# Modulated transformer stack: window attention, gated convolution, pooling mixers and gated FFN

A Trainium2 kernel in raw Bass, and a series of changes to it. Each change is traced through the code, then its result is given.

The kernel runs a list of phases, each a matrix product whose units are taken two per trip, and SyncE, ScalarE, VectorE and PE each walk the same list with their own program. SyncE loads weights into `raw`, ScalarE and VectorE split them into `whi` and `wlo`, PE sums three products into `pair`, and the two elementwise engines drain the result. Modulation vectors are built alongside: `ada` on VectorE accumulates into `acc`, `reduce_ada` on PE turns `acc` into columns of the PSUM bank `adap`, and `take_mod` adds the bias and writes them to `modv`. After a phase for which `finals(ph)` holds, sums of squares, `root`, `reciprocal` and `norm` rebuild `hhi` and `hlo` for the next phase, through `hp` before a `pool` phase; the last norm writes `fin` instead. The indexing fixes `KT` at 8, `SEQ` at 256 with two streams and 12 modulation groups per layer; counting semaphores such as `h_done`, `lo_done`, `drained` and `ada_reduced` order everything.

## The inputs

The reference program's inputs, by name, type and shape:

~~~text
x: float32 [1, 256, 1024]
c: float32 [1, 1024]
ctx: float32 [1, 256, 1024]
c_ctx: float32 [1024]
adaln_w: float32 [4, 1024, 6144]
adaln_b: float32 [4, 6144]
norm_mix_g: float32 [4, 1024]
norm_ffn_g: float32 [4, 1024]
ffn_w1: float32 [4, 1024, 2816]
ffn_w3: float32 [4, 1024, 2816]
ffn_w2: float32 [4, 2816, 1024]
na_w_qkv: float32 [2, 1024, 3072]
na_w_o: float32 [2, 1024, 1024]
na_rpb: float32 [2, 16, 15, 31]
sc_w_in: float32 [1, 1024, 3072]
sc_conv_w: float32 [1, 3, 1024]
sc_w_out: float32 [1, 1024, 1024]
pool_w: float32 [1, 4, 256, 256]
pool_scale: float32 [1, 1024]
final_g: float32 [1024]
~~~

## The kernel

This version passes the check below. Parts that the changes do not touch are left out, as marked.

~~~python
from contextlib import ExitStack
from typing import NamedTuple
import numpy as np
import concourse.bass as bass
from concourse import mybir
F32 = mybir.dt.float32
F32R = mybir.dt.float32r
ALU = mybir.AluOpType
ACT = mybir.ActivationFunctionType
AXX = mybir.AxisListType.X
P = 128
EPS = 1e-6
GRID_W = 64
WIN_W = 16
CONV_W = 3
POOL_WINDOWS = (2, 4, 8, 16)
N_MOD = 6
BIG = 3.0e38
UC = 256
AC = 512
PAD = 8
class Phase(NamedTuple):
# ... lines 23 to 35 left out
def sections(ph):
    total = ph.units // 2
    cuts = sorted({0, min(ph.ada_iters, total), total - 1, total})
    for a, b in zip(cuts, cuts[1:]):
        yield a, b - a, a < ph.ada_iters, a == total - 1
def iterate(eng, first, count, body):
    if count == 1:
        body(first)
    else:
        with eng.Fori(first, first + count) as i:
            body(i)
def plan(kt, ff_tiles, depth, n_tok, n_lat):
    phases = []
    counts = {"unit": 0, "ada": 0, "chunk": 0}
    groups = N_MOD * kt * P // AC
    def add(name, layer, units, slabs, tokens, ada_iters=0, ada_layer=0, ada_group=0, chunks=0, **kw):
        phases.append(Phase(name, layer, units, slabs, tokens, counts["unit"], ada_iters=ada_iters,
                            ada_layer=ada_layer, ada_group=ada_group, ada_unit0=counts["ada"],
                            chunk0=counts["chunk"], **kw))
        counts["unit"] += units
        counts["ada"] += 2 * ada_iters
        counts["chunk"] += chunks
    wide = kt * P // UC
    half = (ff_tiles // 2 + 1) // 2 * 2
    for layer in range(depth):
        kind = layer % 3
        last = layer == depth - 1
        tok = n_lat if last else n_tok
        own = 2 if layer == 0 else 0
        if kind == 0:
            add("k", layer, wide, kt, n_tok, fresh=True, ada_iters=own, ada_group=4)
            add("q", layer, wide, kt, tok, ada_iters=own, ada_group=6)
            add("v", layer, wide, kt, n_tok, ada_iters=own, ada_group=8)
            add("wo", layer, wide, kt, tok, ada_iters=own, ada_group=10)
        elif kind == 1:
            add("conv", layer, 2 * wide, kt, tok, fresh=True)
            add("gateb", layer, wide, kt, tok, chunks=wide)
            add("scout", layer, wide, kt, tok)
        else:
            add("pool", layer, len(POOL_WINDOWS), kt // len(POOL_WINDOWS), tok, chunks=wide)
        nxt = 0 if last else 1
        tiles = (half, ff_tiles - half)
        per = [nxt * tiles[0] // 2, nxt * 2]
        per.append(nxt * (groups - sum(per)))
        add("up", layer, tiles[0], kt, tok, per[0], layer + 1, 0, tiles[0] // 2, fresh=True)
        add("down", layer, 2 * wide, tiles[0] // 2, tok, per[1], layer + 1, per[0])
        add("up", layer, tiles[1], kt, tok, per[2], layer + 1, per[0] + per[1], tiles[1] // 2,
            tile0=tiles[0])
        add("down", layer, 2 * wide, tiles[1] // 2, tok, tile0=tiles[0])
    return phases
def build(nc, x, c, ctx, c_ctx, adaln_w, adaln_b, norm_mix_g, norm_ffn_g, ffn_w1, ffn_w3, ffn_w2,
          na_w_qkv, na_w_o, na_rpb, sc_w_in, sc_conv_w, sc_w_out, pool_w, pool_scale, final_g, out):
    _, SEQ, D = x.shape
    CTX = ctx.shape[1]
    DEPTH = adaln_w.shape[0]
    FF = ffn_w1.shape[2]
    HEADS, DR, DC = na_rpb.shape[1:]
    KT = D // P
    TOK = SEQ + CTX
    ROWS = SEQ // GRID_W
    HD = D // HEADS
    SCALE = float(HD) ** -0.5
    FT = FF // P
    NC = N_MOD * KT
    AG = AC // P
# ... lines 101 to 103 left out
    HALF = phases[[p.name for p in phases].index("up")].units
    place = [(nc.sbuf_base + 63) // 64 * 64]
    def at(name, shape, dt, offset):
        return nc.alloc_sbuf_tensor_at(name, [P] + shape, dt, offset=offset)
# ... lines 108 to 130 left out
    PW = SEQ + 2 * PAD
# ... lines 132 to 135 left out
    PG = 2 * D // AC
# ... lines 137 to 140 left out
    TR = 6
# ... lines 142 to 171 left out
    pair = [nc.alloc_psum_tensor(f"pair{p}", [P, 2, 512], F32) for p in range(2)]
    sbank = [pair[0][:, 0, :], pair[0][:, 1, :], pair[1][:, 0, :], pair[1][:, 1, :]]
    ptb = [nc.alloc_psum_tensor(f"ptb{p}", [P, 512], F32) for p in range(2)]
    adap = nc.alloc_psum_tensor("adap", [P, 512], F32)
    ssp = nc.alloc_psum_tensor("ssp", [P, 512], F32)
# ... lines 177 to 179 left out
    V_B = 0
    V_GM = DEPTH * NC
    V_GF = V_GM + DEPTH * KT
    V_CW = V_GF + DEPTH * KT
    V_PS = V_CW + CONV_W * KT
    V_FG = V_PS + KT
    V_C = V_FG + KT
    V_END = V_C + 2 * KT
# ... lines 188 to 204 left out
    def sem(name):
        return nc.alloc_semaphore(name)
# ... lines 207 to 232 left out
    def norm_tokens(r):
        return SEQ if r >= 2 * DEPTH - 1 else TOK
    ATT = [layer for layer in range(DEPTH) if layer % 3 == 0]
    JOBS = {layer: (2 * SEQ // P if layer == DEPTH - 1 else 2 * TOK // P) for layer in ATT}
    JBASE = {layer: sum(KT * JOBS[m] for m in ATT if m < layer) for layer in ATT}
# ... lines 238 to 240 left out
    def width(qt):
        return TOK if qt < SEQ // P else CTX
    def finals(ph):
        return ph.name in ("wo", "scout", "pool") or (ph.name == "down" and ph.tile0 > 0)
    def norm_of(ph):
        return 2 * ph.layer + (2 if ph.name == "down" else 1)
    def pair_base(r):
        return (KT // 2) * (r - 1)
    def streams(r):
        return norm_tokens(r) // SEQ
    def stream_base(r):
        return sum(streams(q) for q in range(r))
    def h_base(r):
        return KT * sum(streams(q) for q in range(r) if not pools(q))
    def pools(r):
        return r % 2 == 0 and (r // 2) % 3 == 2 and r < 2 * DEPTH
    def cols(s):
        return slice(s * SEQ, (s + 1) * SEQ)
# ... lines 259 to 295 left out
    with nc.Block() as block:
        @block.sync
        def _(sp):
            def load(ph, i, par):
                n = i * 2 + (ph.unit0 + par)
                if not (isinstance(i, int) and n < 2):
                    sp.wait_ge(lo_done, n - 1)
                sp.dma_start(raw[:, par, 0:ph.slabs, :], weight_src(ph, i, par)).then_inc(raw_in[par], 16)
            def load_ada(ph, i, par):
                a = i * 2 + (ph.ada_unit0 + par)
# ... lines 306 to 336 left out
                    def body(i):
                        for par in range(2):
                            if not last:
                                load(ph, i + 1, par)
                            elif nxt:
                                load(nxt, 0, par)
                            if ada:
                                load_ada(ph, i, par)
# ... lines 345 to 352 left out
        def _(pool):
# ... lines 354 to 389 left out
            def widest_sums():
                r = [q for q in range(2 * DEPTH) if pools(q)][0]
                pool.wait_ge(hh_done, KT * stream_base(r + 1))
                pool.wait_ge(pads_ready, 1)
                window_sums(len(POOL_WINDOWS) - 1, nc.gpsimd, link).then_inc(sums_ready, 1)
            for a, layer in enumerate(ATT):
                J, B = JOBS[layer], JBASE[layer]
                def masks(j, start):
                    for par in range(2):
# ... lines 399 to 403 left out
                        nc.gpsimd.tensor_tensor(
                            biasm[:, par, :, :].rearrange("p q (r c) -> p (q r) c", c=GRID_W),
                            braw[:, par, :, :].rearrange("p q (r c) -> p (q r) c", c=GRID_W),
                            wide_mask, ALU.add).then_inc(bias_ready, 1)
                masks(0, True)
                with pool.Fori(1, KT) as j:
# ... lines 410 to 413 left out
        def _(pe):
            mm, tp = nc.tensor.matmul, nc.tensor.transpose
            def reduce_ada(ph, i):
                a = i * 2 + (ph.ada_unit0 + 1)
                pe.wait_ge(ada_ops, a * 8 + 8)
                for s in range(2):
                    for t in range(AG):
                        col = (i + ph.ada_group) * AG + (s * NC + t)
                        ins = mm(adap[:, bass.ds(col, 1)], acc[:, s, t * P:(t + 1) * P], ones[:, 0:1],
                                 start=True, stop=True)
                ins.then_inc(ada_reduced, 1)
            def source(ph, kt, par, n):
                if ph.name == "down":
                    t = par * ph.slabs + kt
                    return uhi[:, t, n], ulo[:, t, n]
                if ph.name == "scout":
                    return yhi[:, kt, n], ylo[:, kt, n]
                return hhi[:, kt, n], hlo[:, kt, n]
            def slab_wait(ph, i, par, kt):
                if ph.name == "scout" and par == 0 and kt % 2 == 0:
                    pe.wait_ge(u_done, ph.chunk0 - KT // 2 + kt // 2 + 1)
                elif ph.name == "down" and (par * ph.slabs + kt) % 2 == 0 or ph.name == "down" and kt == 0:
                    chunks = (HALF if ph.tile0 == 0 else FT - HALF) // 2
                    pe.wait_ge(u_done, ph.chunk0 - chunks + (par * ph.slabs + kt) // 2 + 1)
            def ready(ph, i, par):
                n = i * 2 + (ph.unit0 + par)
                if ph.name == "pool":
                    pe.wait_ge(u_done, ph.chunk0 + 2 * i + par + 1)
                pe.wait_ge(lo_done, n + 1)
                if not (isinstance(i, int) and n < 2):
                    pe.wait_ge(drained[par], i + ph.unit0 // 2)
            def slab(ph, i, par, kt, n):
                for m in range(2):
                    ins = products(ph, i, par, kt, n, m, pair[par][:, m, n])
                return ins
            def products(ph, i, par, kt, n, m, o):
# ... lines 450 to 453 left out
                mm(o, whi[:, par, kt, w], b, start=False, stop=False)
                return mm(o, wlo[:, par, kt, w], a, start=False, stop=kt == ph.slabs - 1)
            def first_units(ph):
                r = 2 * ph.layer + (1 if ph.name == "up" else 0)
                for s in range(ph.tokens // SEQ):
                    for par in range(2):
                        if s == 0:
                            ready(ph, 0, par)
                        for kt in range(ph.slabs):
                            if par == 0:
                                pe.wait_ge(h_done, h_base(r) + s * KT + kt + 1)
                            ins = slab(ph, 0, par, kt, cols(s))
                        if s == ph.tokens // SEQ - 1:
                            ins.then_inc(pe_done, 1)
# ... lines 468 to 477 left out
            def unit(ph, i, par, start, reduced=None):
                ready(ph, i, par)
                out = pair[par]
                if ph.name == "v":
                    for tt in range(ph.tokens // P):
                        t = slice(tt * P, (tt + 1) * P)
                        o = out[:, tt // 2, tt % 2 * UC:(tt % 2 + 1) * UC]
                        for kt in range(ph.slabs):
                            mm(o, hhi[:, kt, t], whi[:, par, kt, :], start=kt == 0, stop=False)
                            mm(o, hlo[:, kt, t], whi[:, par, kt, :], start=False, stop=False)
                            ins = mm(o, hhi[:, kt, t], wlo[:, par, kt, :], start=False,
                                     stop=kt == ph.slabs - 1)
                        if reduced and tt == 0:
                            reduce_ada(*reduced)
                    ins.then_inc(pe_done, 1)
                    return
                for kt in range(ph.slabs):
                    if start:
                        slab_wait(ph, i, par, kt)
                    ins = slab(ph, i, par, kt, slice(0, ph.tokens))
                    if reduced and kt == ph.slabs // 2:
                        reduce_ada(*reduced)
                ins.then_inc(pe_done, 1)
            def keep_warm(count):
                for _ in range(count):
                    mm(ptb[1][:, 0:P], ident[:, :], ident[:, :], start=True, stop=True)
            def sum_squares(r, s):
                pe.wait_ge(acc_done, 7 * (r + 1))
                mm(ssb[s], ones[:, :], acc2[:, 0, cols(s)], start=True, stop=False)
                mm(ssb[s], ones[:, :], acc2[:, 1, cols(s)], start=False, stop=False)
                pe.wait_ge(sq_done, KT * r + (KT - 1 + s if streams(r) == 2 else KT))
                for m in range(2):
                    ins = mm(ssb[s], ones[:, :], sq[:, m, cols(s)], start=False, stop=m == 1)
                ins.then_inc(ss_done, 1)
            def attention(layer):
                J, B = JOBS[layer], JBASE[layer]
                NJ = J * KT
                last_v = [p for p in phases if p.name == "v" and p.layer == layer][0]
                uses = (last_v.unit0 + last_v.units) // 2
                keep_warm(6)
                pe.wait_ge(drained[0], uses)
                pe.wait_ge(drained[1], uses)
                def scores(t):
# ... lines 521 to 525 left out
                    mm(sbank[t % 4][:, TOK - w:TOK], qT[f, j, qt * P:(qt + 1) * P], kT[f, j, TOK - w:TOK],
                       start=True, stop=True).then_inc(s_done, 1)
                def turn(t):
                    _, qt = job(layer, t % J)
# ... lines 530 to 613 left out
            first_ada(3)
            pe.wait_ge(sd_done, 2)
            turn_ada(2)
            turn_ada(3)
            owed = None
            for ph in phases:
                if ph.name == "wo":
                    pe.wait_ge(ot_free, 2 * KT * (ATT.index(ph.layer) + 1))
                total = ph.units // 2
                cuts = sorted({0, 1, total - 1, total, min(ph.ada_iters + 1, total)})
                for first, end in zip(cuts, cuts[1:]):
                    def body(i):
                        if first == 0:
                            reduced = owed
                        else:
                            reduced = (ph, i - 1) if first <= ph.ada_iters else None
                        if ph.fresh and first == 0:
                            first_units(ph)
                            if reduced:
                                reduce_ada(*reduced)
                            return
                        unit(ph, i, 0, first == 0, reduced)
                        if finals(ph) and streams(norm_of(ph)) == 2 and end == total and end - first == 1:
                            last_unit(ph, i)
                        else:
                            unit(ph, i, 1, first == 0)
                    iterate(pe, first, end - first, body)
                owed = (ph, total - 1) if ph.ada_iters == total else None
                if owed and ph.name == "v":
                    reduce_ada(*owed)
                    owed = None
                if ph.name == "v":
                    attention(ph.layer)
                if finals(ph):
                    if streams(norm_of(ph)) == 1:
                        sum_squares(norm_of(ph), 0)
                    if norm_of(ph) < 2 * DEPTH:
                        keep_warm(12)
            for t in range(SEQ // P):
                for kt in range(KT):
                    if t == 0:
                        pe.wait_ge(t_done, KT * stream_base(2 * DEPTH) + kt + 1)
                    ins = tp(sbank[2 * t + kt // 4][:, kt % 4 * P:(kt % 4 + 1) * P],
                             fin[:, kt, t * P:(t + 1) * P], ident[:, :])
                ins.then_inc(fin_tr, 1)
        @block.scalar
        def _(act):
            go = nc.scalar.activation
            def split_hi(ph, i, par):
                n = i * 2 + (ph.unit0 + par)
                act.wait_ge(raw_in[par], (i + (ph.unit0 // 2 + 1)) * 16)
                if not (isinstance(i, int) and n < 2):
                    act.wait_ge(pe_done, n - 1)
                go(whi[:, par, 0:ph.slabs, :], raw[:, par, 0:ph.slabs, :], ACT.Copy).then_inc(hi_done, 1)
            def square(r, i, m, n):
                if not (isinstance(i, int) and i == 0):
                    act.wait_ge(acc_done, i * 2 + (7 * r + m))
                elif r:
                    act.wait_ge(ss_done, stream_base(r))
                go(sq[:, m, 0:n], xT[:, i * 2 + m, 0:n], ACT.Square).then_inc(sq_done, 1)
            def last_squares(r, s):
                act.wait_ge(acc_done, 7 * (r + 1))
                for m in range(2):
                    ins = go(sq[:, m, cols(s)], xT[:, KT - 2 + m, cols(s)], ACT.Square)
                    if m or streams(r) == 1:
                        ins.then_inc(sq_done, 1)
            def drain(ph, i, par):
# ... lines 681 to 696 left out
                elif ph.name == "v":
                    act.wait_ge(pe_done, nn + 1)
                    go(vt[:, :, bass.ds(u * UC, UC)],
                       pair[par][:, :, :].rearrange("p a (b c) -> p (a b) c", c=UC), ACT.Copy)\
                        .then_inc(drained[par], 1)
                elif ph.name == "up" and par == 0:
                    act.wait_ge(pe_done, nn + 1)
                    act.wait_ge(drained[1], i + ph.unit0 // 2)
                    go(gs[:, :, 0:n], src, ACT.Silu).then_inc(drained[par], 1)
                elif ph.name == "conv" and par == 0:
                    act.wait_ge(pe_done, nn + 1)
                    act.wait_ge(drained[1], i + ph.unit0 // 2)
# ... lines 709 to 711 left out
                go(dst, tb[:, :, 0:n], ACT.Copy).then_inc(uhi_done, 1)
            def pool_hi(g):
                chunk_hi(hhi[:, 2 * g:2 * g + 2, :], TOK, tb_ready, g + 1)
            def root(r, s):
                act.wait_ge(ss_done, stream_base(r) + s + 1)
                if r:
                    act.wait_ge(t_done, KT * stream_base(r))
                go(rstd[:, cols(s)], ssb[s], ACT.Sqrt, bias=epst[:, 0:1], scale=1.0 / D)\
                    .then_inc(sd_done, 1)
            def norm(r):
                layer, mix = r // 2, r % 2 == 0
                if r == 2 * DEPTH:
                    return
                for s in range(streams(r)):
                    for kt in range(KT):
                        p = s * KT + kt
                        act.wait_ge(t_done, KT * stream_base(r) + p + 1)
                        b0 = (0 if mix else 3) * KT + kt
                        dst = hp[:, 2 * kt + s, PAD:PAD + SEQ] if pools(r) else hhi[:, kt, cols(s)]
                        go(dst, tr[:, p % TR, :], ACT.Identity, bias=modv[:, layer % 2, s, b0:b0 + 1])\
                            .then_inc(hh_done, 1)
            def attention(layer):
                J, B = JOBS[layer], JBASE[layer]
                a = ATT.index(layer)
                def exps(j, idx, start):
                    _, qt = job(layer, idx)
                    w = width(qt)
                    t = j * J + (B + idx)
                    act.wait_ge(nm_done, t + 1)
                    if not (start and idx < 4):
                        act.wait_ge(tr_done, t - 3)
                    if not start:
                        act.wait_ge(o_done, t - J + 1)
                    go(prob[:, idx % 4, 0:w], sbank[idx % 4][:, TOK - w:TOK], ACT.Exp,
                       bias=nmx[:, idx:idx + 1], accum_out=rsum[:, idx:idx + 1]).then_inc(p_done, 1)
                def copy_turned(j, idx, start):
                    _, qt = job(layer, idx)
                    t = j * J + (B + idx)
                    act.wait_ge(tr_done, t + 1)
                    if not (start and idx < 2):
                        act.wait_ge(pv_done, t - 1)
                    go(ptsb[:, idx % 2, 0:width(qt)], ptb[idx % 2][:, 0:width(qt)], ACT.Copy)\
                        .then_inc(pt_done, 1)
                def out_hi(j):
                    n = J // 4 * P
                    for half in range(2):
                        act.wait_ge(ot_done, j * 2 + (2 * KT * a + half + 1))
                        go(hhi[:, j, half * n:(half + 1) * n], obank[half][:, 0:n], ACT.Copy)\
                            .then_inc(ot_hi, 1)
                def tile(j, start):
                    for idx in range(J):
                        exps(j, idx, start)
                        if idx:
                            copy_turned(j, idx - 1, start)
                        elif not start:
                            copy_turned(j - 1, J - 1, False)
                        if idx == 1 and not start:
                            out_hi(j - 1)
                tile(0, True)
                with act.Fori(1, KT) as j:
                    tile(j, False)
                copy_turned(KT - 1, J - 1, False)
                out_hi(KT - 1)
# ... lines 775 to 781 left out
            def copy_rows(g):
                act.wait_ge(apro_done, g + 1)
                if g >= 2:
                    act.wait_ge(arow_out, g - 1)
                go(arow[0:2, g % 2, :], ptb[g % 2][0:2, :], ACT.Copy).then_inc(arow_done, 1)
# ... lines 787 to 790 left out
                if kt == KT // 2:
                    copy_rows(0)
            for s in range(2):
                last_squares(0, s)
            copy_rows(1)
            split_hi(phases[0], 0, 0)
            copy_rows(2)
            root(0, 0)
            root(0, 1)
            split_hi(phases[0], 0, 1)
            copy_rows(3)
            norm(0)
            for k, ph in enumerate(phases):
                nxt = following.get(k)
                if finals(ph) or ph.name == "v":
                    go(preload[:, k:k + 1], epst[:, 0:1], ACT.Exp if ph.name == "v" else ACT.Sqrt)
                for first, count, ada, last in sections(ph):
                    def body(i):
                        for par in range(2):
                            drain(ph, i, par)
                            if not last:
                                split_hi(ph, i + 1, par)
                            elif nxt and not (finals(ph) and par == 1):
                                split_hi(nxt, 0, par)
                            if ph.name == "pool" and not last:
                                pool_hi(i * 2 + par + 2)
                            if ph.name == "up" and par == 1:
                                chunk_hi(uhi[:, bass.ds(i * 2, 2), 0:ph.tokens], ph.tokens,
                                         drained[1], i + (ph.unit0 // 2 + 1))
# ... lines 820 to 822 left out
                            if finals(ph):
                                if last and par == 1:
                                    continue
                                elif ph.name != "down":
                                    q = i * 2 + par
                                elif par == 1:
                                    q = i
                                else:
# ... lines 831 to 838 left out
                    attention(ph.layer)
                if finals(ph):
                    r = norm_of(ph)
                    for s in range(streams(r)):
                        if s == 0 and streams(r) == 2:
                            act.wait_ge(xt_done, pair_base(r + 1))
                        else:
                            act.wait_ge(drained[1], (ph.unit0 + ph.units) // 2)
                        last_squares(r, s)
                        if s == streams(r) - 1 and nxt:
                            split_hi(nxt, 0, 1)
                        root(r, s)
                    norm(r)
                    if pools(r):
                        for g in range(2):
                            pool_hi(g)
            for t in range(SEQ // P):
                act.wait_ge(fin_tr, t + 1)
                for b in range(2):
                    go(fout[:, t, b * 512:(b + 1) * 512], sbank[2 * t + b], ACT.Copy).then_inc(fin_ev, 1)
        @block.vector
        def _(dve):
# ... lines 861 to 866 left out
            def split_lo(ph, i, par):
                n = i * 2 + (ph.unit0 + par)
                dve.wait_ge(hi_done, n + 1)
                tt(wlo[:, par, 0:ph.slabs, :], raw[:, par, 0:ph.slabs, :],
                   whi[:, par, 0:ph.slabs, :].bitcast(F32), ALU.subtract).then_inc(lo_done, 1)
            def ada(ph, i, par):
                a = i * 2 + (ph.ada_unit0 + par)
                dve.wait_ge(ada_in[par], (i + (ph.ada_unit0 // 2 + 1)) * 16)
                if par == 0 and not (isinstance(i, int) and a < 2):
                    dve.wait_ge(ada_reduced, i + ph.ada_unit0 // 2)
                for k in range(4):
                    for s in range(2):
                        o = 2 * k + s
                        src = araw[:, par, k, :]
                        w = sc[:, 4 * par + k, s:s + 1]
                        if par == 0 and k == 0:
                            ins = ts(acc[:, s, :], src, w, None, ALU.mult)
                        else:
                            dve.wait_ge(ada_ops, a * 8 + (o - 1))
                            ins = stt(out=acc[:, s, :], in0=src, scalar=w, in1=acc[:, s, :],
                                      op0=ALU.mult, op1=ALU.add)
                        ins.then_inc(ada_ops, 1)
            def take_mod(layer, part0, part1, extra=None):
                c0, c1 = part0 * KT, part1 * KT
                for s in range(2):
                    ins = tt(modv[:, layer % 2, s, c0:c1], adap[:, s * NC + c0:s * NC + c1],
                             vecs[:, V_B + layer * NC + c0:V_B + layer * NC + c1], ALU.add)
                link(ins)
# ... lines 895 to 911 left out
            def last_residual(ph):
                part = 5 if ph.name == "down" else 2
                if ph.name == "down":
                    dve.wait_ge(drained[0], (ph.unit0 + ph.units) // 2)
                for s in range(2):
                    if s == 0:
                        dve.wait_ge(half_done, norm_of(ph))
                    else:
                        dve.wait_ge(pe_done, ph.unit0 + ph.units)
                    for m in range(2):
                        t = KT - 2 + m
                        c0 = part * KT + t
                        gate = pgate[:, s, t:t + 1] if ph.name == "pool" else modv[:, ph.layer % 2, s, c0:c0 + 1]
                        ins = stt(out=xT[:, t, cols(s)], in0=pair[1][:, s, cols(m)], scalar=gate,
                                  in1=xT[:, t, cols(s)], op0=ALU.mult, op1=ALU.add)
                    ins.then_inc(drained[1] if s else xt_done, 1)
            def add_squares(r, q, n):
                for m in range(2):
                    dve.wait_ge(sq_done, q * 2 + (KT * r + m + 1))
                    dve.wait_ge(acc_done, q * 2 + (7 * r + m + 1))
                    tt(acc2[:, m, 0:n], acc2[:, m, 0:n], sq[:, m, 0:n], ALU.add).then_inc(acc_done, 1)
            def start_squares(r):
                if r:
                    dve.wait_ge(ss_done, stream_base(r))
                nc.vector.memset(acc2[:, :, :], 0.0).then_inc(acc_done, 1)
            def scales(r):
                if r == 2 * DEPTH:
                    return
                layer, mix = r // 2, r % 2 == 0
                v0 = (V_GM if mix else V_GF) + layer * KT
                p0 = (1 if mix else 4) * KT
                for s in range(streams(r)):
                    ins = stt(out=moda[:, s, :], in0=modv[:, layer % 2, s, p0:p0 + KT], scalar=1.0,
                              in1=vecs[:, v0:v0 + KT], op0=ALU.add, op1=ALU.mult)
                link(ins)
            def reciprocal(r, s):
                dve.wait_ge(sd_done, stream_base(r) + s + 1)
                link(nc.vector.reciprocal(rstd[:, cols(s)], rstd[:, cols(s)]))
            def norm(r, nxt):
                layer, mix = r // 2, r % 2 == 0
                base = KT * stream_base(r)
                pieces = KT * streams(r)
                def scaled(p):
                    s, kt = p // KT, p % KT
                    if p >= TR and r < 2 * DEPTH:
                        if pools(r):
                            dve.wait_ge(hh_done, base + p - TR + 1)
                        else:
                            dve.wait_ge(h_done, h_base(r) + p - TR + 1)
                    final = r == 2 * DEPTH
                    stt(out=fin[:, kt, :] if final else tr[:, p % TR, :], in0=xT[:, kt, cols(s)],
                        scalar=vecs[:, V_FG + kt:V_FG + kt + 1] if final else moda[:, s, kt:kt + 1],
                        in1=rstd[:, cols(s)], op0=ALU.mult, op1=ALU.mult).then_inc(t_done, 1)
                def low(p):
                    s, kt = p // KT, p % KT
                    dve.wait_ge(hh_done, base + p + 1)
                    c0 = (0 if mix else 3) * KT + kt
                    stt(out=hlo[:, kt, cols(s)], in0=tr[:, p % TR, :],
                        scalar=modv[:, layer % 2, s, c0:c0 + 1],
                        in1=hhi[:, kt, cols(s)].bitcast(F32), op0=ALU.add, op1=ALU.subtract)\
                        .then_inc(h_done, 1)
                for p in range(pieces + 1):
                    if p < pieces and p != KT:
                        scaled(p)
                    if p and r < 2 * DEPTH and not pools(r):
                        low(p - 1)
                    if p == KT and nxt:
                        split_lo(nxt, 0, 1)
                    if p == KT and streams(r) == 2:
                        reciprocal(r, 1)
                        scaled(p)
                if pools(r):
                    dve.wait_ge(hh_done, base + pieces)
            def pooled_tiles(ph, g):
                win = POOL_WINDOWS[g]
                hw = win // 2
                if g == len(POOL_WINDOWS) - 1:
                    dve.wait_ge(sums_ready, 1)
                else:
                    link(window_sums(g, nc.vector, link))
                sums = pw[:, 2 if g == len(POOL_WINDOWS) - 1 else g % 2, g % 2, :, PAD:PAD + SEQ]
                for c0, n in ((0, hw), (SEQ - hw + 1, hw - 1)):
                    if n:
                        e0 = 0 if c0 == 0 else 2 * PAD - n
                        ins = tt(sums[:, :, c0:c0 + n], sums[:, :, c0:c0 + n],
                                 ratio[:, g, e0:e0 + n].unsqueeze(1).to_broadcast([P, 4, n]), ALU.mult)
                link(ins)
                dve.wait_ge(u_done, ph.chunk0 + g)
                stt(out=tb[:, :, :].rearrange("p m (s t) -> p (m s) t", s=2), in0=sums, scalar=1.0 / win,
                    in1=hp[:, 4 * g:4 * g + 4, PAD:PAD + SEQ], op0=ALU.mult, op1=ALU.subtract)\
                    .then_inc(tb_ready, 1)
                chunk_lo(ph.chunk0 + g, hhi[:, 2 * g:2 * g + 2, :], hlo[:, 2 * g:2 * g + 2, :], TOK)
            def attention(layer):
                J, B = JOBS[layer], JBASE[layer]
                a = ATT.index(layer)
                def maxima(j, idx):
                    p, qt = job(layer, idx)
                    t = j * J + (B + idx)
                    s = sbank[idx % 4]
                    dve.wait_ge(s_done, t + 1)
                    if width(qt) == TOK:
                        dve.wait_ge(bias_ready, j * 2 + (a * HEADS + p + 1))
                    ins = nc.vector.reduce_max(mx[:, 1, idx:idx + 1], s[:, SEQ:TOK], AXX)
                    if width(qt) == TOK:
                        ins = nc.vector.tensor_tensor_reduce(s[:, 0:SEQ], s[:, 0:SEQ], biasm[:, p, qt, :], 1.0,
                                                             -BIG, ALU.add, ALU.max, mx[:, 0, idx:idx + 1])
                    ins.then_inc(mx_done, 1)
                    dve.wait_ge(mx_done, t + 1)
                    if width(qt) == TOK:
                        ins = ts(nmx[:, idx:idx + 1], mx[:, 0, idx:idx + 1], mx[:, 1, idx:idx + 1], -1.0,
                                 ALU.max, ALU.mult)
                    else:
                        ins = ts(nmx[:, idx:idx + 1], mx[:, 1, idx:idx + 1], -1.0, None, ALU.mult)
                    ins.then_inc(nm_done, 1)
                def normalise(j, idx, start):
                    p, qt = job(layer, idx)
                    t = j * J + (B + idx)
                    dve.wait_ge(pv_done, t + 1)
                    nc.vector.reciprocal(rinv[:, idx:idx + 1], rsum[:, idx:idx + 1]).then_inc(ri_done, 1)
                    dve.wait_ge(ri_done, t + 1)
                    if idx == 0 and not start:
                        dve.wait_ge(ot_done, j * 2 + 2 * KT * a)
                    ts(otok[:, qt, p * HD:(p + 1) * HD], obank[idx % 2][:, 0:HD], rinv[:, idx:idx + 1], None,
                       ALU.mult).then_inc(o_done, 1)
                def out_lo(j):
                    n = J // 4 * P
                    for half in range(2):
                        dve.wait_ge(ot_hi, j * 2 + (2 * KT * a + half + 1))
                        c0 = half * n
                        tt(hlo[:, j, c0:c0 + n], obank[half][:, 0:n], hhi[:, j, c0:c0 + n].bitcast(F32),
                           ALU.subtract).then_inc(ot_free, 1)
                def tile(j, start):
                    for idx in range(J):
                        maxima(j, idx)
                        if idx == 3 and not start:
                            out_lo(j - 1)
                        if idx >= 3:
                            normalise(j, idx - 3, start)
                        elif not start:
                            normalise(j - 1, J - 3 + idx, False)
                tile(0, True)
                with dve.Fori(1, KT) as j:
                    tile(j, False)
                normalise(KT - 1, J - 3, False)
                normalise(KT - 1, J - 2, False)
                normalise(KT - 1, J - 1, False)
                out_lo(KT - 1)
# ... lines 1059 to 1102 left out
            for kt in range(KT):
                dve.wait_ge(xtr_done, kt + 1)
                nc.vector.tensor_copy(xT[:, kt, :], sbank[kt % 4]).then_inc(x_init, 1)
                if kt % 2 and kt < KT - 1:
                    add_squares(0, kt // 2, TOK)
            split_lo(phases[0], 0, 0)
            reciprocal(0, 0)
            dve.wait_ge(vecs_done, 1)
            dve.wait_ge(arow_out, PG)
            take_mod(0, 0, 2)
            scales(0)
            norm(0, phases[0])
            for k, ph in enumerate(phases):
                nxt = following.get(k)
                if finals(ph):
                    start_squares(norm_of(ph))
                split_last = finals(ph) and streams(norm_of(ph)) == 2
                if ph.name == "down" and ph.tile0 and ph.layer < DEPTH - 1:
                    dve.wait_ge(ada_reduced, ph.ada_unit0 // 2)
                    take_mod(ph.layer + 1, 0, N_MOD)
                for first, count, with_ada, last in sections(ph):
                    def body(i):
                        for par in range(2):
                            if with_ada and not (last and par == 1 and split_last):
                                ada(ph, i, par)
                            if last and par == 1 and split_last:
                                last_residual(ph)
                            else:
                                drain(ph, i, par)
                            if ph.name == "gateb":
                                q = i * 2 + par
                                t = bass.ds(q * 2, 2)
                            if not last:
                                split_lo(ph, i + 1, par)
                            elif nxt and not (finals(ph) and par == 1):
                                split_lo(nxt, 0, par)
                            if ph.name == "pool" and not last:
                                pooled_tiles(ph, i * 2 + par + 2)
                            if ph.name == "up" and par == 1:
                                t = bass.ds(i * 2, 2)
                                chunk_lo(i + ph.chunk0, uhi[:, t, 0:ph.tokens], ulo[:, t, 0:ph.tokens], ph.tokens)
                            if ph.name == "gateb":
                                chunk_lo(q + ph.chunk0, yhi[:, t, :], ylo[:, t, :], ph.tokens)
                            if finals(ph):
                                if ph.name != "down":
                                    if not (last and par == 1):
                                        add_squares(norm_of(ph), i * 2 + par, ph.tokens)
                                elif par == 1 and not last:
                                    add_squares(norm_of(ph), i, ph.tokens)
                    if ph.name == "up" and ph.layer == 0 and not ph.tile0 and last:
                        dve.wait_ge(ada_reduced, ph.ada_unit0 // 2 + ph.ada_iters - 1)
                        take_mod(0, 5, 6)
                    iterate(dve, first, count, body)
                if ph.name == "v":
                    if ph.ada_iters:
                        dve.wait_ge(ada_reduced, ph.ada_unit0 // 2 + ph.ada_iters)
                        take_mod(0, 2, 5)
                    attention(ph.layer)
                if finals(ph):
                    r = norm_of(ph)
                    pooled = pools(r)
                    if pooled:
                        nl = r // 2
                        for s in range(2):
                            ins = tt(pgate[:, s, :], modv[:, nl % 2, s, 2 * KT:3 * KT],
                                     vecs[:, V_PS:V_PS + KT], ALU.mult)
                        nc.vector.memset(hp[:, :, 0:PAD], 0.0)
                        nc.vector.memset(hp[:, :, PAD + SEQ:PW], 0.0).then_inc(pads_ready, 1)
                    scales(r)
                    reciprocal(r, 0)
                    norm(r, nxt)
                    if ph.ada_iters == ph.units // 2:
                        ada(ph, ph.ada_iters - 1, 1)
                    if pooled:
                        pooled_tiles(following[k], 0)
                        pooled_tiles(following[k], 1)
_INS = ["x", "c", "ctx", "c_ctx", "adaln_w", "adaln_b", "norm_mix_g", "norm_ffn_g", "ffn_w1", "ffn_w3",
        "ffn_w2", "na_w_qkv", "na_w_o", "na_rpb", "sc_w_in", "sc_conv_w", "sc_w_out", "pool_w",
        "pool_scale", "final_g"]
def kernel(**inputs):
    import numpy as _np
    import concourse.bacc as _bacc
# ... lines 1185 to 1188 left out
    for name in _INS:
        a = _np.ascontiguousarray(inputs[name])
        arrays[f"in_{name}_dram"] = a
        args.append(nc.dram_tensor(f"in_{name}_dram", a.shape, _mybir.dt.from_np(a.dtype), kind="ExternalInput").ap())
    shape = inputs["x"].shape
    args.append(nc.dram_tensor("out_0_dram", shape, _mybir.dt.float32, kind="ExternalOutput").ap())
# ... lines 1195 to 1198 left out
~~~

## The check

Each version is built for the chip and then run in the instruction-level simulator with its race detector on. The run must end, and the outputs must be finite and agree with the reference within bounds. A version can fail by a data race (a PSUM bank conflict among them), a semaphore race, a deadlock, NaN or inf, wrong values, a read of memory that it has not written, or a refusal by the build. The simulator fills memory that was never written with NaN and refuses most reads of bytes that still belong to an earlier tile.

## Change 1, to the kernel above

~~~diff
--- before.py
+++ after.py
@@ -1123,7 +1123,7 @@
                 for first, count, with_ada, last in sections(ph):
                     def body(i):
                         for par in range(2):
-                            if with_ada and not (last and par == 1 and split_last):
+                            if with_ada:
                                 ada(ph, i, par)
                             if last and par == 1 and split_last:
                                 last_residual(ph)
@@ -1149,9 +1149,6 @@
                                         add_squares(norm_of(ph), i * 2 + par, ph.tokens)
                                 elif par == 1 and not last:
                                     add_squares(norm_of(ph), i, ph.tokens)
-                    if ph.name == "up" and ph.layer == 0 and not ph.tile0 and last:
-                        dve.wait_ge(ada_reduced, ph.ada_unit0 // 2 + ph.ada_iters - 1)
-                        take_mod(0, 5, 6)
                     iterate(dve, first, count, body)
                 if ph.name == "v":
                     if ph.ada_iters:
@@ -1171,8 +1168,9 @@
                     scales(r)
                     reciprocal(r, 0)
                     norm(r, nxt)
-                    if ph.ada_iters == ph.units // 2:
-                        ada(ph, ph.ada_iters - 1, 1)
+                    if ph.name == "wo" and ph.ada_iters:
+                        dve.wait_ge(ada_reduced, ph.ada_unit0 // 2 + ph.ada_iters)
+                        take_mod(0, 5, 6)
                     if pooled:
                         pooled_tiles(following[k], 0)
                         pooled_tiles(following[k], 1)
~~~

The Vector engine now runs `wo`'s last `ada` inside the loop, before `last_residual`, and takes part 5 of `modv` right after `norm` of that phase instead of near the end of the first `up`. Two things are to be checked: whether PE can raise `ada_reduced` to the awaited count using only work issued before that wait, and whether `acc` is free when the earlier `ada` writes it.

In layer 0 `wo` has `ada_unit0` 12 and two ada trips, so Vector waits for `ada_reduced` 6 + 2 = 8. PE issues that eighth reduction behind `first_units` of `up`, which needs 16 `h_done` increments of this norm, `lo_done` for both first units of `up`, and `drained`. `norm`, both `split_lo` calls, the last `drain` and `last_residual` all stand ahead of the new wait. The reduction's own condition, `ada_ops` at 15 * 8 + 8 = 128, is met by the `ada` call now in the loop.

The trip's par 0 call overwrites `acc` after `ada_reduced` 1 + 6 = 7, when PE has read the previous sums. The par 1 call only adds to that `acc`, and PE reads it at 128. The next overwrite, in `up`, waits for 8.

`take_mod(0, 5, 6)` reads columns 40 to 47, and 88 to 95 for stream 1. PE's next `adap` write needs `ada_ops` 144, raised behind that read on a queue which the Trainium skill's page "TensorE: Matmul & The Clock Gate" calls strict FIFO.

Verdict: it passes the check.

Result: the version passed the check.

## Change 2, to the kernel above

This one passes the check and is taken as given; a later change starts from it.

~~~diff
--- before.py
+++ after.py
@@ -430,7 +430,9 @@
                     return yhi[:, kt, n], ylo[:, kt, n]
                 return hhi[:, kt, n], hlo[:, kt, n]
             def slab_wait(ph, i, par, kt):
-                if ph.name == "scout" and par == 0 and kt % 2 == 0:
+                if ph.name == "k" and par == 0 and kt == 0:
+                    pe.wait_ge(h_done, h_base(2 * ph.layer + 1))
+                elif ph.name == "scout" and par == 0 and kt % 2 == 0:
                     pe.wait_ge(u_done, ph.chunk0 - KT // 2 + kt // 2 + 1)
                 elif ph.name == "down" and (par * ph.slabs + kt) % 2 == 0 or ph.name == "down" and kt == 0:
                     chunks = (HALF if ph.tile0 == 0 else FT - HALF) // 2
~~~

## Change 3, on top of change 2

~~~diff
--- before.py
+++ after.py
@@ -497,7 +497,7 @@
                     if start:
                         slab_wait(ph, i, par, kt)
                     ins = slab(ph, i, par, kt, slice(0, ph.tokens))
-                    if reduced and kt == ph.slabs // 2:
+                    if reduced and kt == 1:
                         reduce_ada(*reduced)
                 ins.then_inc(pe_done, 1)
             def keep_warm(count):
~~~

In `unit`, the pending `reduce_ada` is issued after slab 1 instead of after the middle slab. Two things are to be checked: whether the `ada_ops` count awaited there is reached without the Vector engine needing the rest of that unit, and whether each phase that carries a pending reduction has a slab 1, so that `ada_reduced` is raised exactly once for it.

A reduction rides in `unit(ph, i, 0, first == 0, reduced)` and belongs to the trip before, or to the last trip of the phase before. `reduce_ada` waits for both `ada` calls of that trip. Vector issues the second of them ahead of the drain of that trip's par 1 unit, whose products PE has issued in full before entering this unit. The first waits for `ada_reduced` one reduction earlier, also issued. In `q`, the reduction carried from `k` needs `ada_ops` (2 + 1) * 8 + 8 = 32, all raised in `k`'s loop. Slabs 2 onward feed only this unit's `pe_done`, which no such call awaits.

`k`, `q`, `wo` and `up` have 8 slabs. The two `down` phases have `tiles[0] // 2` and `tiles[1] // 2`; with two of 12 groups in the first `down`, the two `up` phases need ten trips together, so `ff_tiles` is at least 20, `half` and `ff_tiles - half` are each at least 10, and each `down` has at least five slabs.

`kt == 1` therefore occurs once per call, and only the par 0 call receives `reduced`. `v` uses its `tt == 0` branch and `first_units` has its own call, both untouched.

Verdict: it passes the check.

Result: the version passed the check.

## Change 4, to the kernel above

~~~diff
--- before.py
+++ after.py
@@ -639,7 +639,9 @@
                             unit(ph, i, 1, first == 0)
                     iterate(pe, first, end - first, body)
                 owed = (ph, total - 1) if ph.ada_iters == total else None
-                if owed and ph.name == "v":
+                if owed and ph.name in ("v", "wo"):
+                    if ph.name == "wo":
+                        pe.wait_ge(sd_done, stream_base(2))
                     reduce_ada(*owed)
                     owed = None
                 if ph.name == "v":
~~~

The reduction still owed when `wo` ends is issued by PE directly after that phase, behind a wait on `sd_done`, instead of after the next phase's `first_units`. Two things are to be checked: whether `sd_done` can reach `stream_base(2)` from sums PE has already issued, and whether the deferred `ada` after `norm` can raise `ada_ops` while PE stands at `reduce_ada`.

`stream_base(2)` is 2 + 2 = 4: two increments from norm 0, then `root(1, 0)` and `root(1, 1)`. Those two wait for `ss_done` 3 and 4, which PE raises in `sum_squares`. With two streams the call after the loop is skipped, and `keep_warm` and `first_units` contain none, so both sums of norm 1 belong to `last_unit`, ahead of the new wait. On the scalar engine, `xt_done` and `drained[1]` come from `wo`'s residuals, and `split_hi(nxt, 0, 1)` needs `pe_done` 16, the units of `k` through `wo`. Nothing asks PE for more.

`reduce_ada` then waits for `ada_ops` 128, completed by the `ada` call behind `norm`. The `reciprocal` calls and that `norm` use `sd_done` 3 and 4, `hh_done`, `hi_done` and its own `h_done`; none of them depends on PE work after this point. The call runs and 128 is reached.

`owed = None` keeps `first_units` from being followed by a second reduction, so `ada_reduced` becomes 8 once. The `sd_done` wait also places the write to `adap` behind the `root` reads of `ssb` for norms 0 and 1, in whichever bank it lies.

Verdict: it passes the check.

Result: the version passed the check.

## Change 5, on top of change 1

~~~diff
--- before.py
+++ after.py
@@ -63,8 +63,8 @@
         tok = n_lat if last else n_tok
         own = 2 if layer == 0 else 0
         if kind == 0:
-            add("k", layer, wide, kt, n_tok, fresh=True, ada_iters=own, ada_group=4)
-            add("q", layer, wide, kt, tok, ada_iters=own, ada_group=6)
+            add("q", layer, wide, kt, tok, fresh=True, ada_iters=own, ada_group=4)
+            add("k", layer, wide, kt, n_tok, ada_iters=own, ada_group=6)
             add("v", layer, wide, kt, n_tok, ada_iters=own, ada_group=8)
             add("wo", layer, wide, kt, tok, ada_iters=own, ada_group=10)
         elif kind == 1:
@@ -430,7 +430,9 @@
                     return yhi[:, kt, n], ylo[:, kt, n]
                 return hhi[:, kt, n], hlo[:, kt, n]
             def slab_wait(ph, i, par, kt):
-                if ph.name == "scout" and par == 0 and kt % 2 == 0:
+                if ph.name == "k" and par == 0 and kt == 0:
+                    pe.wait_ge(h_done, h_base(2 * ph.layer + 1))
+                elif ph.name == "scout" and par == 0 and kt % 2 == 0:
                     pe.wait_ge(u_done, ph.chunk0 - KT // 2 + kt // 2 + 1)
                 elif ph.name == "down" and (par * ph.slabs + kt) % 2 == 0 or ph.name == "down" and kt == 0:
                     chunks = (HALF if ph.tile0 == 0 else FT - HALF) // 2
@@ -495,7 +497,7 @@
                     if start:
                         slab_wait(ph, i, par, kt)
                     ins = slab(ph, i, par, kt, slice(0, ph.tokens))
-                    if reduced and kt == ph.slabs // 2:
+                    if reduced and kt == 1:
                         reduce_ada(*reduced)
                 ins.then_inc(pe_done, 1)
             def keep_warm(count):
@@ -629,8 +631,6 @@
                             reduced = (ph, i - 1) if first <= ph.ada_iters else None
                         if ph.fresh and first == 0:
                             first_units(ph)
-                            if reduced:
-                                reduce_ada(*reduced)
                             return
                         unit(ph, i, 0, first == 0, reduced)
                         if finals(ph) and streams(norm_of(ph)) == 2 and end == total and end - first == 1:
@@ -639,7 +639,9 @@
                             unit(ph, i, 1, first == 0)
                     iterate(pe, first, end - first, body)
                 owed = (ph, total - 1) if ph.ada_iters == total else None
-                if owed and ph.name == "v":
+                if owed and ph.name in ("v", "wo"):
+                    if ph.name == "wo":
+                        pe.wait_ge(sd_done, stream_base(2))
                     reduce_ada(*owed)
                     owed = None
                 if ph.name == "v":
@@ -718,7 +720,7 @@
                     act.wait_ge(t_done, KT * stream_base(r))
                 go(rstd[:, cols(s)], ssb[s], ACT.Sqrt, bias=epst[:, 0:1], scale=1.0 / D)\
                     .then_inc(sd_done, 1)
-            def norm(r):
+            def norm(r, nxt):
                 layer, mix = r // 2, r % 2 == 0
                 if r == 2 * DEPTH:
                     return
@@ -730,6 +732,8 @@
                         dst = hp[:, 2 * kt + s, PAD:PAD + SEQ] if pools(r) else hhi[:, kt, cols(s)]
                         go(dst, tr[:, p % TR, :], ACT.Identity, bias=modv[:, layer % 2, s, b0:b0 + 1])\
                             .then_inc(hh_done, 1)
+                    if s == 0 and nxt:
+                        split_hi(nxt, 0, 1)
             def attention(layer):
                 J, B = JOBS[layer], JBASE[layer]
                 a = ATT.index(layer)
@@ -797,9 +801,8 @@
             copy_rows(2)
             root(0, 0)
             root(0, 1)
-            split_hi(phases[0], 0, 1)
             copy_rows(3)
-            norm(0)
+            norm(0, phases[0])
             for k, ph in enumerate(phases):
                 nxt = following.get(k)
                 if finals(ph) or ph.name == "v":
@@ -845,10 +848,8 @@
                         else:
                             act.wait_ge(drained[1], (ph.unit0 + ph.units) // 2)
                         last_squares(r, s)
-                        if s == streams(r) - 1 and nxt:
-                            split_hi(nxt, 0, 1)
                         root(r, s)
-                    norm(r)
+                    norm(r, nxt)
                     if pools(r):
                         for g in range(2):
                             pool_hi(g)
@@ -971,15 +972,14 @@
                         in1=hhi[:, kt, cols(s)].bitcast(F32), op0=ALU.add, op1=ALU.subtract)\
                         .then_inc(h_done, 1)
                 for p in range(pieces + 1):
-                    if p < pieces and p != KT:
-                        scaled(p)
-                    if p and r < 2 * DEPTH and not pools(r):
-                        low(p - 1)
                     if p == KT and nxt:
                         split_lo(nxt, 0, 1)
                     if p == KT and streams(r) == 2:
                         reciprocal(r, 1)
+                    if p < pieces:
                         scaled(p)
+                    if p and r < 2 * DEPTH and not pools(r):
+                        low(p - 1)
                 if pools(r):
                     dve.wait_ge(hh_done, base + pieces)
             def pooled_tiles(ph, g):
~~~

The change puts `q` before `k`, makes `k` wait on `h_done`, moves PE's `reduce_ada` calls, and reorders `split_hi`, `split_lo`, `scaled` and `low` around `norm`. Two things are to be checked: whether `k` reads `hhi` and `hlo` only after both streams are normalised when `q` covers one, and whether the waits on `hi_done`, `hh_done` and `t_done` form no cycle between the two `norm` functions.

`first_units` of `q` waits for eight `h_done` increments per stream it covers, so with `tok = n_lat` only stream 0 is awaited. `k` is no longer `fresh`: its first unit calls `slab_wait`, which waits for `h_base(2 * ph.layer + 1)`, that is `h_base(2 * ph.layer)` plus 8 * 2. `low` raises `h_done` once per piece behind that piece's `hh_done`, so 16 covers `hhi` and `hlo` of both streams. All 16 come from `norm`, ahead of `q`'s drains.

Counting from the start of a norm, the scalar engine does eight activations on `t_done` 1 to 8, then `split_hi`, then waits for `t_done` 9. Vector has issued `scaled(0)` to `scaled(7)` before `p == KT`, and its `low` calls so far need `hh_done` up to 7. There `split_lo` takes its `hi_done`, `reciprocal` its `sd_done`, and `scaled(8)`, needing `h_done` 3 of the 7 present, raises `t_done` 9. No circle forms.

`wo`'s reduction is issued after `sd_done` 4, its `ada` calls already run; `owed` is `None` at every `fresh` phase.

Verdict: it passes the check.

Result: the version passed the check.

## Change 6, on top of change 5

~~~diff
--- before.py
+++ after.py
@@ -1155,6 +1155,9 @@
                         dve.wait_ge(ada_reduced, ph.ada_unit0 // 2 + ph.ada_iters)
                         take_mod(0, 2, 5)
                     attention(ph.layer)
+                if ph.name == "wo" and ph.ada_iters:
+                    dve.wait_ge(ada_reduced, ph.ada_unit0 // 2 + ph.ada_iters)
+                    take_mod(0, 5, 6)
                 if finals(ph):
                     r = norm_of(ph)
                     pooled = pools(r)
@@ -1168,9 +1171,6 @@
                     scales(r)
                     reciprocal(r, 0)
                     norm(r, nxt)
-                    if ph.name == "wo" and ph.ada_iters:
-                        dve.wait_ge(ada_reduced, ph.ada_unit0 // 2 + ph.ada_iters)
-                        take_mod(0, 5, 6)
                     if pooled:
                         pooled_tiles(following[k], 0)
                         pooled_tiles(following[k], 1)
~~~

The Vector engine now waits on `ada_reduced` and takes part 5 of `modv` before `scales`, `reciprocal` and `norm` of `wo` instead of after them. Two things are to be checked: whether PE's wait on `sd_done` and its `reduce_ada` can finish without anything those three functions produce, and whether `take_mod` reads `adap` while no other engine is using that bank.

PE leaves `wo`'s loop, waits for `sd_done` 4 and issues `reduce_ada`. The third and fourth increments are `root(1, 0)` and `root(1, 1)`. They need `t_done` 16 from norm 0, `ss_done` 3 and 4, and squares that wait for `xt_done`, `drained[1]` and `acc_done` 14. Vector has raised its share of these in norm 0, `start_squares`, `add_squares`, `residual` and `last_residual`, all before the moved wait, and `split_hi(nxt, 0, 1)` now sits in the scalar `norm`, behind both roots. `ada_ops` 128 comes from the loop. So `ada_reduced` reaches 6 + 2 = 8 with no use of `scales`, `reciprocal` or `norm`.

At 8, PE's writes of the reduction are complete and `sd_done` 4 has already put both `root` reads behind it, whichever bank holds `ssb`. PE continues with `keep_warm` in `ptb[1]` and `first_units` in `pair`. Its next `adap` write is the first reduction of `up`, held by `ada_ops` 17 * 8 + 8 = 144, whose `ada` calls follow `take_mod` on Vector's strict FIFO queue.

The columns written to `modv`, 40 to 47, are not those of parts 3 and 4 that this norm reads.

Verdict: it passes the check.

Result: the version passed the check.

## Change 7, to the kernel above

~~~diff
--- before.py
+++ after.py
@@ -1117,6 +1117,9 @@
                 if finals(ph):
                     start_squares(norm_of(ph))
                 split_last = finals(ph) and streams(norm_of(ph)) == 2
+                if ph.name == "down" and ph.layer == 0 and not ph.tile0:
+                    dve.wait_ge(ada_reduced, KT)
+                    take_mod(0, 5, 6)
                 if ph.name == "down" and ph.tile0 and ph.layer < DEPTH - 1:
                     dve.wait_ge(ada_reduced, ph.ada_unit0 // 2)
                     take_mod(ph.layer + 1, 0, N_MOD)
~~~

The change adds a second `take_mod(0, 5, 6)` before the first `down` of layer 0, behind a wait for `ada_reduced` to reach `KT`, and keeps the one in `up`. Two things are to be checked: whether the part 5 columns of `adap` still hold layer 0's values there, and whether that wait keeps the read apart from the `reduce_ada` owed by `up`.

Part 5 is columns 40 to 47 of `adap`, and 88 to 95 for stream 1: groups 10 and 11, last written by `wo`. The first `up` reduces groups 0 to `ada_iters - 1`. `per` must fit that count plus 2 into 12, so the highest group is at most 9 and its columns end at 39 or below, 87 or below for stream 1. The values read are still layer 0's.

`ada_reduced` 8 counts `wo`'s last reduction, and Vector already waited for `8 + ada_iters - 1` inside `up`, so the new wait holds nothing back. `up` has as many ada trips as trips, so its last reduction is `owed`, and PE issues it in `down`'s first unit after slab `slabs // 2`. Up to there PE needs that unit's `lo_done`, `drained[0]`, `u_done` for early chunks and `ada_ops` of `up`'s last trip, all raised before the added read.

So PE's `mm` into `adap` and Vector's `tt` out of it are unordered, on all 128 partitions. The Trainium skill's page "PSUM — Partial Sum Buffer" counts two engines on one bank and quadrant as a collision even at disjoint columns.

Verdict: it fails with a data race.

Result: the version failed with a data race.

~~~text
PsumBankConflict: PSUM bank conflict (core 0): DVE READ(adap) and the earlier PE WRITE(adap) both use PSUM bank 6, partitions 0-31, and nothing orders them: the earlier instruction is PE instruction #2512 and engine DVE is only synchronized with PE instructions through #2485. Two engines may not access one 2048-byte PSUM bank within the same 32-partition quadrant at the same time, reads included and whether or not their bytes overlap (here partitions 0-127 on PE and 0-127 on DVE): the bank is one single-ported RAM per partition and the hardware does not arbitrate. On trn2 the NEFF runs to completion and NRT reports TRAINIUM_NC_ERROR_TYPE_PSUM_COLLISION (NRT_EXEC_COMPLETED_WITH_ERR, code 1004), a colliding read can return corrupted data and a colliding Activation or DVE write is mostly dropped; measured for every pairing of a PE write, an Activation read or write and a DVE read or write in one block, clean across quadrants and across banks. Order the two with a semaphore wait, or put them on different banks. (neuron-cc's scheduler fences such pairs, in a pass concourse does not run; Tile serializes the accesses to each PSUM bank.)
[cut]
~~~

## Change 8, on top of change 5

~~~diff
--- before.py
+++ after.py
@@ -497,7 +497,7 @@
                     if start:
                         slab_wait(ph, i, par, kt)
                     ins = slab(ph, i, par, kt, slice(0, ph.tokens))
-                    if reduced and kt == 1:
+                    if reduced and kt == ph.slabs // 2:
                         reduce_ada(*reduced)
                 ins.then_inc(pe_done, 1)
             def keep_warm(count):
@@ -972,14 +972,15 @@
                         in1=hhi[:, kt, cols(s)].bitcast(F32), op0=ALU.add, op1=ALU.subtract)\
                         .then_inc(h_done, 1)
                 for p in range(pieces + 1):
+                    if p < pieces and p != KT:
+                        scaled(p)
+                    if p and r < 2 * DEPTH and not pools(r):
+                        low(p - 1)
                     if p == KT and nxt:
                         split_lo(nxt, 0, 1)
                     if p == KT and streams(r) == 2:
                         reciprocal(r, 1)
-                    if p < pieces:
                         scaled(p)
-                    if p and r < 2 * DEPTH and not pools(r):
-                        low(p - 1)
                 if pools(r):
                     dve.wait_ge(hh_done, base + pieces)
             def pooled_tiles(ph, g):
~~~

The change moves `reduce_ada` in `unit` back to the middle slab and restores the earlier order in the Vector engine's `norm`, where `low` precedes `split_lo`, `reciprocal` and `scaled` at `p == KT`. Two things are to be checked: whether `scaled` runs exactly once per piece for one and for two streams, and whether `split_lo` gets its `hi_done` from the `split_hi` now inside the scalar engine's `norm`.

With one stream `pieces` is 8. The first test, `p < pieces and p != KT`, calls `scaled` for 0 to 7; at p = 8 it is false, and `streams(r) == 2` is false too. That is eight calls. With two streams `pieces` is 16: the first test skips 8 alone, and the block behind `reciprocal(r, 1)` supplies `scaled(8)` before p reaches 9. Sixteen calls, in piece order, match the `t_done` counts.

Counting within the norm, the scalar engine's `norm` runs eight activations on `t_done` 1 to 8, then `split_hi(nxt, 0, 1)`, then asks for `t_done` 9. At p = 8 Vector's `low(7)` needs `hh_done` 8, which the eighth activation gives. `split_lo` then needs the `hi_done` of `split_hi`, the scalar engine's next work, whose `pe_done` target, where it has one, is the end of the previous phase. `reciprocal` uses `sd_done` from a `root` before `norm`. `scaled(8)` needs `h_done` 3 where 8 stand, and raises `t_done` 9.

The middle slab exists once in every unit with a reduction, and its `ada_ops` come from the trip before.

Verdict: it passes the check.

Result: the version passed the check.

## Change 9, on top of change 5

~~~diff
--- before.py
+++ after.py
@@ -430,9 +430,7 @@
                     return yhi[:, kt, n], ylo[:, kt, n]
                 return hhi[:, kt, n], hlo[:, kt, n]
             def slab_wait(ph, i, par, kt):
-                if ph.name == "k" and par == 0 and kt == 0:
-                    pe.wait_ge(h_done, h_base(2 * ph.layer + 1))
-                elif ph.name == "scout" and par == 0 and kt % 2 == 0:
+                if ph.name == "scout" and par == 0 and kt % 2 == 0:
                     pe.wait_ge(u_done, ph.chunk0 - KT // 2 + kt // 2 + 1)
                 elif ph.name == "down" and (par * ph.slabs + kt) % 2 == 0 or ph.name == "down" and kt == 0:
                     chunks = (HALF if ph.tile0 == 0 else FT - HALF) // 2
@@ -497,7 +495,7 @@
                     if start:
                         slab_wait(ph, i, par, kt)
                     ins = slab(ph, i, par, kt, slice(0, ph.tokens))
-                    if reduced and kt == 1:
+                    if reduced and kt == ph.slabs // 2:
                         reduce_ada(*reduced)
                 ins.then_inc(pe_done, 1)
             def keep_warm(count):
@@ -972,14 +970,15 @@
                         in1=hhi[:, kt, cols(s)].bitcast(F32), op0=ALU.add, op1=ALU.subtract)\
                         .then_inc(h_done, 1)
                 for p in range(pieces + 1):
+                    if p < pieces and p != KT:
+                        scaled(p)
+                    if p and r < 2 * DEPTH and not pools(r):
+                        low(p - 1)
                     if p == KT and nxt:
                         split_lo(nxt, 0, 1)
                     if p == KT and streams(r) == 2:
                         reciprocal(r, 1)
-                    if p < pieces:
                         scaled(p)
-                    if p and r < 2 * DEPTH and not pools(r):
-                        low(p - 1)
                 if pools(r):
                     dve.wait_ge(hh_done, base + pieces)
             def pooled_tiles(ph, g):
~~~

The change removes `k`'s wait on `h_done`, moves `reduce_ada` back to the middle slab, and restores the earlier order in the Vector engine's `norm`. Two things are to be checked: whether `lo_done` and `drained` order `k`'s reads of the context columns of `hhi` and `hlo` after `norm` when `q` covers only `SEQ`, and whether `split_lo` at `p == KT` gets its `hi_done` without a cycle.

Let `q` start at unit U, so `k` starts at U + 4. `ready` makes `k`'s first unit wait for `lo_done` U + 5. `split_lo` gives U + 1 ahead of `norm`, U + 2 inside `norm` at p = 8, U + 3 and U + 4 in `q`'s first trip, and U + 5 in its second. In Vector's program that fifth call stands behind all 16 `low` calls, each of which waited for its piece's `hh_done`. The Trainium skill's page "PSUM — Partial Sum Buffer" calls VectorE's queue strict FIFO, so `lo_done` U + 5 covers `hhi` and `hlo` of both streams. `drained[0]` too comes from drains of `q`, which the scalar engine runs after its `norm`. `q` itself reads only streams that `first_units` awaited.

At p = 8 Vector does `low(7)` on the norm's eighth `hh_done`, then `split_lo`. The scalar engine follows its eighth activation with `split_hi(nxt, 0, 1)`, before it asks for the ninth `t_done`, and that call needs `pe_done` of finished phases only. Vector then does `reciprocal` and `scaled(8)`, giving that ninth count. Neither engine awaits something the other holds back.

Verdict: it passes the check.

Result: the version passed the check.
